# A change to a kernel

A Trainium2 kernel in raw Bass. Each change is traced through the code before it is run; then its result is given, and at the end why.

## The inputs

From the reference program:

~~~python
D_MODEL = 1024
BATCH = 1
SEQ = 1024
DEPTH = 1
DEC_BATCH = 8
DEC_SEQ = 16
PAST_LEN = 1024
CHUNK = 64
Q_BLOCK = 2 * CHUNK
N_HEADS = 16
HEAD_DIM = D_MODEL // N_HEADS
ATT_W = N_HEADS * HEAD_DIM
D_RNN = D_MODEL
RNN_BLOCKS = 16
RNN_BW = D_RNN // RNN_BLOCKS
CONV_W = 4
RG_C = 8.0
D_FF = ((8 * D_MODEL // 3 + 255) // 256) * 256
N_BRANCH = 2
N_MOD = 9
MACARON_W = 0.5
EPS = 1e-6
FGT_BIAS_INIT = 3.0
IN_COLS = 2 * D_RNN + 3 * ATT_W + N_HEADS + N_BRANCH * D_MODEL
IN_SPLITS = (D_RNN, 2 * D_RNN, 2 * D_RNN + ATT_W, 2 * D_RNN + 2 * ATT_W, 2 * D_RNN + 3 * ATT_W, 2 * D_RNN + 3 * ATT_W + N_HEADS, 2 * D_RNN + 3 * ATT_W + N_HEADS + D_MODEL)
kernel_name = 'hybrid_rglru_fox_macaron_stream_step'
~~~

The reference program's inputs, by name, type and shape:

~~~text
x_prompt: float32 [1, 1024, 1024]
x_sample: float32 [8, 16, 1024]
cache_k: float32 [1, 8, 1024, 16, 64]
cache_v: float32 [1, 8, 1024, 16, 64]
cache_logf: float32 [1, 8, 1024, 16]
state_conv: float32 [1, 8, 3, 1024]
state_rglru: float32 [1, 8, 1024]
c_prompt: float32 [1, 1024]
c_sample: float32 [8, 1024]
w_ada: float32 [1, 1024, 9216]
b_ada: float32 [1, 9216]
ffn1_norm: float32 [1, 1024]
ffn1_w1: float32 [1, 1024, 2816]
ffn1_w3: float32 [1, 1024, 2816]
ffn1_w2: float32 [1, 2816, 1024]
mix_norm: float32 [1, 1024]
w_in: float32 [1, 1024, 7184]
b_fgt: float32 [1, 16]
conv_w: float32 [1, 4, 1024]
conv_b: float32 [1, 1024]
rg_wa: float32 [1, 16, 64, 64]
rg_ba: float32 [1, 1024]
rg_wx: float32 [1, 16, 64, 64]
rg_bx: float32 [1, 1024]
rg_lam: float32 [1, 1024]
w_br_rnn: float32 [1, 1024, 1024]
w_br_att: float32 [1, 1024, 1024]
w_out: float32 [1, 1024, 1024]
ffn2_norm: float32 [1, 1024]
ffn2_w1: float32 [1, 1024, 2816]
ffn2_w3: float32 [1, 1024, 2816]
ffn2_w2: float32 [1, 2816, 1024]
final_norm: float32 [1024]
w_ada_f: float32 [1024, 2048]
b_ada_f: float32 [2048]
~~~

## The kernel

This version passes the check below. Parts that the changes do not touch are left out, as marked.

~~~python
import numpy as np
from contextlib import ExitStack
import concourse.bass as bass
from concourse import mybir
F32 = mybir.dt.float32
F32R = mybir.dt.float32r
ALU = mybir.AluOpType
ACT = mybir.ActivationFunctionType
AX = mybir.AxisListType
D = 1024
TP, SB, ST = 1024, 8, 16
TS = SB * ST
T = TP + TS
PAST = 1024
H, HD = 16, 64
KT = D // 128
CH = 384
NC = T // CH
CP = TP - (NC - 1) * CH
DFF = 2816
FF_PAIRS = DFF // 256
NMOD = 11
NSEQ = 1 + SB
# ... lines 24 to 26 left out
CREDIT = 4
ds = bass.ds
def tokens_of(chunk):
    return slice(chunk * CH, (chunk + 1) * CH)
# ... lines 31 to 33 left out
def program(nc, ctx, a, o):
    def sb(stack, name, shape, dt=F32):
        return stack.enter_context(nc.sbuf_tensor(name, shape, dt))
    S = {}
    def sem(name):
        if name not in S:
            S[name] = ctx.enter_context(nc.semaphore(name))
        return S[name]
    psum = ctx.enter_context(nc.psum_tensor("psum", [128, 8 * 512], F32))
    ps = [psum[:, 512 * n:512 * n + 512] for n in range(8)]
# ... lines 44 to 49 stand in the diff
    w_hi = [sb(ctx, f"w_hi{n}", [128, 2048], F32R) for n in range(2)]
    w_lo = [sb(ctx, f"w_lo{n}", [128, 2048], F32R) for n in range(2)]
    mods = sb(ctx, "mods", [128, NMOD, KT, NSEQ])
    params = sb(ctx, "params", [128, 88 + 96])
    ident = sb(ctx, "ident", [128, 128])
    ones = sb(ctx, "ones", [128, 128])
    eps_col = sb(ctx, "eps_col", [128, 1])
# ... lines 57 to 78 left out
    x = sb(xs, "x", [128, KT, T])
    setup = ExitStack()
    x_rows = [sb(setup, f"x_rows{n}", [128, D]) for n in range(2)]
    vec_rows = [sb(setup, "vec_rows0", [88, 128]), sb(setup, "vec_rows1", [96, 128])]
    c_rows = sb(setup, "c_rows", [NSEQ, D])
    cT = sb(setup, "cT", [128, KT, NSEQ])
    mod_rows = [sb(setup, f"mod_rows{n}", [NSEQ, 512]) for n in range(2)]
    state_rows = [sb(setup, "h0_rows", [SB * KT, 128])] + [sb(setup, f"conv_rows{n}", [96, 128]) for n in range(2)]
    wfl_raw = sb(setup, "wfl_raw", [128, KT, H])
# ... lines 88 to 97 stand in the diff
    gated = [sb(ffnf, f"gated{n}", [128, CH]) for n in range(2)]
    u_f = [sb(ffnf, f"u_f{n}", [128, CH]) for n in range(2)]
# ... lines 100 to 107 stand in the diff
    projf = ExitStack()
    st = [sb(projf, f"st{n}", [128, T]) for n in range(2)]
    tok = [sb(projf, f"tok{n}", [128, 3, 128]) for n in range(2)]
    lft = sb(projf, "lft", [128, T // 128, H])
    rnnf = ExitStack()
    PAD = CONV_W - 1
    XP = PAD + TP
    xpad = [sb(rnnf, f"xpad{n}", [128, XP + SB * (PAD + ST)]) for n in range(2)]
    xc = [sb(rnnf, f"xc{n}", [128, T]) for n in range(2)]
    rt = [sb(rnnf, f"rt{n}", [128, T]) for n in range(2)]
    it = [sb(rnnf, f"it{n}", [128, T]) for n in range(2)]
    gl = [sb(rnnf, f"gl{n}", [128, T]) for n in range(2)]
    bd = sb(rnnf, "bd", [128, 4, 128])
# ... lines 121 to 154 left out
    o_rows = sb(satf, "o_rows", [128, 128])
    satf.close()
# ... lines 157 to 163 stand in the diff
    zf.close()
    CONSTS = 4
    NORMS_BEFORE = 3
    B_FFN1 = 0
    B_PROJ = B_FFN1 + 3 * FF_PAIRS
    N_PROJ = 28
    B_BRR = B_PROJ + N_PROJ
    B_BRA = B_BRR + 4
    B_OUT = B_BRA + 4
    B_FFN2 = B_OUT + 4
    FFN_SLOTS = [(0, 1, 2, 3), (1, 2, 0, 3), (0, 2, 1, 3)]
    PROJ_SLOTS = [(0, 1, 2, 3), (1, 2, 0, 2), (0, 2, 1, 3), (1, 2, 2, 3), (0, 2, 0, 3), (1, 2, 1, 3), (0, 2, 0, 2)]
    BRR_SLOTS = [(0, 1, 2, 3), (1, 2, 1, 3), (0, 2, 0, 3), (1, 2, 1, 2)]
    PAIR_SLOTS = [(0, 2, 0, 2), (1, 2, 1, 2)]
    FFN1_RAWS = (0, 0)
    PROJ_RAWS = (FFN1_RAWS[0] + 2 * FF_PAIRS, FFN1_RAWS[1] + FF_PAIRS)
    BRR_RAWS = (PROJ_RAWS[0] + 16, PROJ_RAWS[1] + 12)
    BRA_RAWS = (BRR_RAWS[0] + 2, BRR_RAWS[1] + 2)
    OUT_RAWS = (BRA_RAWS[0] + 2, BRA_RAWS[1] + 2)
    FFN2_RAWS = (OUT_RAWS[0] + 2, OUT_RAWS[1] + 2)
    def load_block(eng, block, slot, source):
        raw, ago, _, _ = slot
        eng.wait_ge(sem("w_lo_done"), block - ago + 1 + CREDIT)
        eng.dma_start(w_raw[raw][:].rearrange("p (k n) -> p k n", n=source.shape[-1]), source).then_inc(
            sem(f"w_raw_loaded{raw}"), 16)
    def split_hi(eng, block, slot, loads_before):
        raw, _, st, ago = slot
        eng.wait_ge(sem(f"w_raw_loaded{raw}"), 16 * (loads_before + 1))
        eng.wait_ge(sem("w_used"), block - ago + 1 + CREDIT)
        eng.activation(w_hi[st][:], w_raw[raw][:], ACT.Copy).then_inc(sem("w_hi_done"), 1)
    def split_lo(eng, block, slot):
        raw, _, st, _ = slot
        eng.wait_ge(sem("w_hi_done"), block + 1)
        eng.tensor_tensor(w_lo[st][:], w_raw[raw][:], w_hi[st][:].bitcast(F32), ALU.subtract).then_inc(
            sem("w_lo_done"), 1)
    def wait_block(eng, block):
        eng.wait_ge(sem("w_lo_done"), block + 1 + CREDIT)
    def mm3(eng, out, whi, wlo, ahi, alo, first, last, opens=None):
# ... lines 202 to 204 left out
        eng.matmul(out, whi, alo, start=False, stop=False)
        return eng.matmul(out, wlo, ahi, start=False, stop=last)
# ... lines 207 to 210 left out
    def kview(w):
        return w.rearrange("(k p) n -> p k n", p=128)
# ... lines 213 to 222 left out
    COL_XR, COL_GR, COL_Q, COL_K, COL_V, COL_FL = (D * n for n in range(6))
    COL_GA, COL_GB = COL_FL + H, COL_FL + H + D
# ... lines 225 to 251 left out
    def setup_sync(eng):
        for n in range(2):
            rows = (["b_ada", "b_ada_f"], ["ffn1_norm", "mix_norm", "ffn2_norm", "final_norm", "conv_w",
                                           "conv_b", "rg_ba", "rg_bx", "rg_lam"])[n]
            at = 0
# ... lines 257 to 282 left out
        eng.dma_start(wfl_raw[:], kview(a["w_in"][0])[:, :, COL_FL:COL_FL + H]).then_inc(sem("fl_loaded"), 16)
# ... lines 284 to 286 left out
        for h in range(16, ADA_HALVES):
            view, at = (w_ada_v, h) if h < 18 else (w_adaf_v, h - 18)
            load_ada(h, h % 4, view[:, :, 512 * at:512 * at + 512])
        eng.wait_ge(sem("bank7_moved"), 3)
        eng.dma_start(past_dram[:, 0:PAST], past_rows[:].rearrange("p k n -> p (k n)")).then_inc(sem("past_stored"), 16)
# ... lines 292 to 323 left out
        eng.affine_select(out=ident[:], in_=ident[:], compare_op=ALU.not_equal, fill=1.0, base=0,
                          pattern=[[-1, 128]], channel_multiplier=1).then_inc(sem("const"), 1)
        eng.memset(mask_f[:], 0.0).then_inc(sem("const"), 1)
        eng.wait_ge(sem("const"), CONSTS + 1)
        eng.affine_select(out=mask_f[:], in_=mask_f[:], compare_op=ALU.is_ge, fill=MASKED, base=0,
                          pattern=[[-1, 128]], channel_multiplier=1).then_inc(sem("const"), 1)
# ... lines 330 to 332 left out
        eng.affine_select(out=mask_f[0:ST, :].rearrange("p (h q) -> p h q", q=ST),
                          in_=mask_f[0:ST, :].rearrange("p (h q) -> p h q", q=ST), compare_op=ALU.not_equal,
                          fill=1.0, base=0, pattern=[[0, 8], [-1, ST]], channel_multiplier=1).then_inc(sem("const"), 1)
    def setup_tensor(eng):
        eng.sem_inc(sem("w_used"), CREDIT - 1)
# ... lines 338 to 351 left out
                eng.wait_ge(sem("x_moved"), tile * 2 + half + 1)
# ... lines 353 to 385 left out
        for half in range(2):
# ... lines 387 to 394 left out
    def setup_vector(eng):
        eng.sem_inc(sem("x_moved"), CREDIT)
# ... lines 397 to 405 left out
                                ps[2 * slot + half][:].rearrange("p (k n) -> p k n", k=4)).then_inc(sem("x_moved"), 1)
# ... lines 407 to 428 left out
        for half in range(2):
            eng.wait_ge(sem("states_turned"), half + 2)
            eng.wait_ge(sem("bank7_moved"), half + 1)
            minus_sums(eng, past_f[:, 512 * half:512 * half + 512], ps[7], past_f[:, 511:512] if half else 0.0).then_inc(sem("bank7_moved"), 1)
# ... lines 433 to 436 left out
        eng.tensor_tensor(wfl_lo[:], wfl_raw[:], wfl_hi[:].bitcast(F32), ALU.subtract).then_inc(sem("fl_w_lo"), 1)
        log1p_vector(eng, [t[:] for t in lam_t], "lam", 2)
        eng.tensor_scalar(lam_t[1][:], params[:, G_LAM:G_LAM + KT], -1.0, 0.0, ALU.mult, ALU.max).then_inc(sem("lam_dve"), 1)
        eng.wait_ge(sem("lam_dve"), LOG1P_STEPS + 1)
        eng.tensor_tensor(lam_t[0][:], lam_t[0][:], lam_t[1][:], ALU.add).then_inc(sem("lam_dve"), 1)
        eng.wait_ge(sem("lam_dve"), LOG1P_STEPS + 2)
        eng.tensor_scalar(sp4[:], lam_t[0][:], 4.0, None, ALU.mult).then_inc(sem("lam_dve"), 1)
# ... lines 444 to 448 left out
        for m, g in ((1, G_FFN1), (4, G_MIX), (7, G_FFN2), (10, G_FINAL)):
            eng.scalar_tensor_tensor(mods[:, m], mods[:, m], 1.0,
                                     params[:, g:g + KT].unsqueeze(2).to_broadcast([128, KT, NSEQ]),
                                     ALU.add, ALU.mult).then_inc(sem("mod_final"), 1)
        for m, half in ((2, 0.5), (5, 1.0), (8, 0.5)):
# ... lines 454 to 514 stand in the diff
        w1v, w3v = kview(w1), kview(w3)
        with eng.Fori(0, FF_PAIRS) as i:
            b = block0 + i * 3
            load_block(eng, b, FFN_SLOTS[0], w1v[:, :, ds(i * 256, 256)])
            load_block(eng, b + 1, FFN_SLOTS[1], w3v[:, :, ds(i * 256, 256)])
            load_block(eng, b + 2, FFN_SLOTS[2],
# ... lines 521 to 527 stand in the diff
                    n = 2 * c + t
                    g = it * 6 + n
                    eng.wait_ge(sem("u_free"), g - 2 + 1 + CREDIT)
                    if t == 0:
                        eng.wait_ge(sem("h_lo"), NC * (0, 2)[f] + c + 1)
                    if n == 0:
                        wait_block(eng, block0 + i * 3 + 1)
                    for which, bank in ((0, 2 * (n % 2)), (1, 2 * (n % 2) + 1)):
                        whi, wlo = wcols(FFN_SLOTS[which][2], t)
                        for k in range(KT):
                            opens = sem("w_used") if (n, which, k) == (0, 0, 0) else None
                            last = mm3(eng, ps[bank][:, 0:CH], whi[k], wlo[k], acts_hi[:, k, tokens_of(c)],
                                       acts_lo[:, k, tokens_of(c)], k == 0, k == KT - 1, opens)
                        if (n, which) == (5, 0):
                            last.then_inc(sem("w_used"), 1)
                    last.then_inc(sem("a_full"), 1)
            wait_block(eng, block0 + i * 3 + 2)
            h2 = w_hi[FFN_SLOTS[2][2]][:].rearrange("p (t n) -> p t n", t=2)
            l2 = w_lo[FFN_SLOTS[2][2]][:].rearrange("p (t n) -> p t n", t=2)
            for c in range(NC):
                eng.wait_ge(sem("u_lo_done"), it * 6 + 2 * c + 2)
                for d in range(KT):
                    eng.wait_ge(sem("y_free"), it * 24 + c * 8 + d - 4 + 1 + CREDIT)
                    for t in range(2):
                        opens = sem("w_used") if (c, d, t) == (0, 0, 0) else None
                        last = mm3(eng, ps[4 + d % 4][:, 0:CH], h2[:, t, 128 * d:128 * d + 128],
# ... lines 554 to 567 stand in the diff
                eng.wait_ge(sem("a_full"), g + 1)
                eng.wait_ge(sem("u_free"), g - 2 + 1 + CREDIT)
# ... lines 570 to 586 stand in the diff
            it = f * FF_PAIRS + i
            for n in range(6):
                g = it * 6 + n
# ... lines 590 to 592 left out
                eng.tensor_tensor(u_f[n % 2][:], ps[2 * (n % 2) + 1][:, 0:CH], gated[n % 2][:],
                                  ALU.mult).then_inc(sem("u_free"), 1)
# ... lines 595 to 599 left out
    def add_gated(eng, bank, xt, d, c, gate, done, step):
        cp = CH if c < NC - 1 else CP
        t0 = c * CH
        if c == NC - 1:
            eng.tensor_tensor(s_tmp[d % 2][:], bank[:, CP:CH].rearrange("p (s t) -> p s t", s=SB),
                              mods[:, gate, d, 1:NSEQ].unsqueeze(2).to_broadcast([128, SB, ST]),
                              ALU.mult).then_inc(sem("s_gated"), 1)
        last = eng.scalar_tensor_tensor(xt[:, d, t0:t0 + cp], bank[:, 0:cp], mods[:, gate, d, 0:1],
                                        xt[:, d, t0:t0 + cp], ALU.mult, ALU.add)
        if c == NC - 1:
            eng.wait_ge(sem("s_gated"), step + 1)
            xs_ = xt[:, d, TP:T].rearrange("p (s t) -> p s t", s=SB)
# ... lines 612 to 678 stand in the diff
            eng.wait_ge(sem("y_even"), tile + 1)
            eng.wait_ge(sem("y_odd"), tile + 1)
            dst = yp[tile] if tile < TP // 128 else o["y_sample"].rearrange("s t d -> (s t) d")
            eng.dma_start(dst, y_rows[tile % 2][:]).then_inc(sem(f"y_stored{tile % 2}"), 16)
# ... lines 683 to 685 left out
    COLS = (COL_XR, COL_GR, COL_Q, COL_K, COL_V, COL_GA, COL_GB)
    XR, GR, Q, K, V, GA, GB = range(7)
    ST_BEFORE = {Q: 0, K: 1, V: 2, GA: 2, GB: 3}
    TOK_BEFORE = (0, 0, 1, 1, 3, 2)
    FL_STEPS = LOG1P_STEPS + 5
# ... lines 691 to 718 stand in the diff
                           acts_lo[:, k, tokens_of(c)], k == 0, k == KT - 1)
            last.then_inc(sem("fl_full"), 1)
        def body(i, first):
            for j in range(7):
                for n in range(6):
# ... lines 724 to 729 stand in the diff
                        e = i * 12 + (j - V) * 6 + n
                        if (j, n) == (V, 0):
                            eng.wait_ge(sem("ri_moved"), i * 12 + 12 + 2)
                        eng.wait_ge(sem("tok_moved"), e + 1)
                        for m in range(3):
                            last = eng.transpose(ps[6 + n % 2][:, 128 * m:128 * m + 128],
                                                 st[t][:, CH * c + 128 * m:CH * c + 128 * m + 128], ident[:])
                        last.then_inc(sem("tok_turned"), 1)
                    if n == 0:
                        wait_block(eng, B_PROJ + i * 7 + j)
                    whi, wlo = wcols(PROJ_SLOTS[j][2], t)
                    for k in range(KT):
                        last = mm3(eng, ps[n][:, 0:CH], whi[k], wlo[k], acts_hi[:, k, tokens_of(c)],
                                   acts_lo[:, k, tokens_of(c)], k == 0, k == KT - 1,
                                   sem("w_used") if (n, k) == (0, 0) else None)
                    last.then_inc(sem("proj_full"), 1)
                    if j == GR and first and n == 5:
                        logf_turn(eng)
                    if j == Q:
                        if n == 0:
                            eng.wait_ge(sem("bd_loaded"), i * 64 + 64)
                            if first:
                                eng.wait_ge(sem("lft_ready"), 1)
                            eng.wait_ge(sem("tok_moved"), i * 12 + 2)
                        if c == 0:
                            eng.wait_ge(sem("conv_ready"), i * 2 + t + 1)
                        for kind in range(2):
                            eng.wait_ge(sem("ri_moved"), i * 12 + 2 * n + kind + 1)
                            eng.matmul(ps[6 + kind][:, 0:CH], bd[:, 2 * kind + t, :], xc[t][:, tokens_of(c)],
                                       start=True, stop=True).then_inc(sem("ri_full"), 1)
        body(0, True)
        with eng.Fori(1, N_IT) as i:
            body(i, False)
    def logf_turn(eng):
        eng.wait_ge(sem("fl_done"), 1)
        eng.wait_ge(sem("fl_z"), 3)
        for m in range(T // 128):
# ... lines 767 to 773 stand in the diff
            eng.wait_ge(sem("fl_full"), c + 1)
            eng.activation(it[1][0:H, tokens_of(c)], ps[3 + c][0:H, 0:CH], ACT.Identity,
                           bias=b_fgt_col[:]).then_inc(sem("fl_z"), 1)
        eng.wait_ge(sem("fl_z"), 3)
        eng.activation(rt[0][0:H, :], it[1][0:H, :], ACT.Abs).then_inc(sem("fl_act"), 1)
        eng.wait_ge(sem("fl_act"), 1)
        eng.activation(rt[0][0:H, :], rt[0][0:H, :], ACT.Exp, scale=-1.0).then_inc(sem("fl_act"), 1)
        log1p_scalar(eng, rt[1][0:H, :], "fl")
        def body(i, first):
            for j in range(7):
                for n in range(6):
# ... lines 785 to 804 left out
                    else:
# ... lines 806 to 808 left out
                        eng.activation(st[t][:, tokens_of(c)], bank, func,
                                       scale=HD ** -0.5 if j == Q else 1.0).then_inc(sem("proj_free"), 1)
# ... lines 811 to 847 left out
    def gates(eng, i, n, first):
# ... lines 849 to 852 left out
        for kind, buf in ((0, rt), (1, it)):
            eng.wait_ge(sem("ri_full"), i * 12 + 2 * n + kind + 1)
            eng.activation(buf[t][:, tokens_of(c)], ps[6 + kind][:, 0:CH], ACT.Sigmoid,
                           bias=gate_p[:, t, kind:kind + 1]).then_inc(sem("ri_moved"), 1)
# ... lines 857 to 872 left out
    class Steps:
        def __init__(self, eng, name, base):
            self.eng, self.sem, self.base, self.n = eng, sem(name), base, 0
        def done(self, instruction):
# ... lines 877 to 881 left out
    def proj_vector(eng):
        eng.sem_inc(sem("rnn_done"), 2)
        eng.wait_ge(sem("x_spilled"), 16)
        eng.wait_ge(sem("h_lo"), 2 * NC)
        eng.memset(bd[:], 0.0).then_inc(sem("bd_clear"), 1)
# ... lines 887 to 892 left out
        def body(i, first):
# ... lines 894 to 952 left out
    def brr_sync(eng):
# ... lines 954 to 981 left out
        eng.dma_start(past_dram[:, PAST:PAST + ST], new_f[:]).then_inc(sem("past_stored"), 16)
        eng.wait_ge(sem("state_out_ready"), 2)
        cp = o["conv_prompt"][0, 0]
# ... lines 985 to 1004 left out
                               sem("w_used") if (n, k) == (0, 0) else None)
# ... lines 1006 to 1026 left out
        for half in range(2):
# ... lines 1028 to 1055 left out
        eng.wait_ge(sem("past_stored"), 32)
# ... lines 1057 to 1069 left out
    def att_tensor(eng):
# ... lines 1071 to 1075 left out
        with eng.Fori(0, PAIRS) as i:
# ... lines 1077 to 1091 left out
            def turn(k):
                hh, qi = k // 8, k % 8
                eng.wait_ge(sem("pa_exp"), i * 16 + k + 1)
                eng.wait_ge(sem("pa_c4"), i * 16 + k + 1)
                for kb in range(qi + 1):
                    if kb == 4:
                        eng.wait_ge(sem("pa_c5"), i * 8 + 4 * hh + qi - 4 + 1)
                    last = eng.transpose(ps[4 + kb // 4][:, 128 * (kb % 4):128 * (kb % 4) + 128],
                                         pr[k % 4][:, 128 * kb:128 * kb + 128], ident[:])
                    if kb == min(3, qi):
                        last.then_inc(sem("pa_t4"), 1)
                if qi >= 4:
                    last.then_inc(sem("pa_t5"), 1)
# ... lines 1105 to 1138 left out
    def att_scalar(eng):
        eng.sem_inc(sem("pa_c4"), 1)
        split_head_hi(eng, 0, 0, 0)
        def body(i, last):
            def exp(k):
                keys = 128 * (k % 8 + 1)
                eng.wait_ge(sem("pa_neg"), i * 16 + k + 1)
                eng.activation(pr[k % 4][:, 0:keys], pr[k % 4][:, 0:keys], ACT.Exp, bias=stat[:, k % 4, 1:2],
                               accum_out=stat[:, k % 4, 2:3]).then_inc(sem("pa_exp"), 1)
            exp(0)
            for k in range(STEPS):
                if k + 1 < STEPS:
                    exp(k + 1)
                cols = 128 * min(4, k % 8 + 1)
                eng.wait_ge(sem("pa_t4"), i * 16 + k + 1)
                eng.wait_ge(sem("pa_pv"), i * 16 + k - 1 + 16)
                eng.activation(pT[k % 2][:, 0:cols], ps[4][:, 0:cols], ACT.Copy).then_inc(sem("pa_c4"), 1)
                if k == 1:
                    split_head_hi(eng, i, i * 2 + 1, 1)
                if k == 9 and not last:
                    split_head_hi(eng, i, i * 2 + 2, 0)
# ... lines 1160 to 1162 left out
    def att_gpsimd(eng):
        eng.sem_inc(sem("pa_split"), 1)
        def body(i, hh):
            hd = i * 2 + hh
            eng.wait_ge(sem("pa_hi"), hd + 1)
            eng.tensor_tensor(k_lo[hh][:], kf[:], k_hi[hh][:].bitcast(F32), ALU.subtract).then_inc(sem("pa_k_lo"), 1)
            eng.wait_ge(sem("pa_k_lo"), hd + 1)
            low = slice(64, 128)
            eng.tensor_tensor(q_hl[hh][low, :], qf[low, :], q_hl[hh][low, :].bitcast(F32), ALU.subtract).then_inc(sem("pa_split"), 1)
# ... lines 1172 to 1224 left out
    def sat_sync(eng):
# ... lines 1226 to 1229 left out
        def keys(b, g):
# ... lines 1231 to 1234 left out
            for half in range(2):
                src = q_dram[512 * g:512 * g + 512, :].rearrange("(p two d) t -> two d p t", two=2, d=HD)[half]
# ... lines 1237 to 1260 left out
    def sat_tensor(eng):
# ... lines 1262 to 1264 left out
        def scores(b, g, turn_last):
            u = b * 2 + g
            base = 1536 * g
            def turn(p):
                for bk, name in enumerate(("sa_kev6", "sa_kev7")):
                    eng.wait_ge(sem(name), u * 4 + p + 1)
                    for m in range(4):
                        last = eng.transpose(ps[6 + bk][:, 128 * m:128 * m + 128],
                                             kc[g][:, 4 * bk + m, 128 * p:128 * p + 128], ident[:])
                    last.then_inc(sem(("sa_kt6", "sa_kt7")[bk]), 1)
# ... lines 1275 to 1295 left out
        def finish(b, g):
            u = b * 2 + g
            base = 1536 * g
# ... lines 1299 to 1329 left out
    def sat_scalar(eng):
        eng.sem_inc(sem("sa_kev6"), 1)
        def stage(vb, vg, ub, ug):
# ... lines 1333 to 1343 left out
            if ub is not None:
                u = ub * 2 + ug
                base = 1536 * ug
# ... lines 1347 to 1357 left out
    def sat_vector(eng):
# ... lines 1359 to 1363 left out
        def stage(vb, vg, ub, ug, wb):
# ... lines 1365 to 1385 left out
            if ub is not None:
                base = 1536 * ug
# ... lines 1388 to 1422 left out
    def merge_sync(eng):
        eng.wait_ge(sem("sa_out"), UNITS + 2)
        def gate(q):
            tile, c = q // 3, q % 3
            if q >= 2:
                eng.wait_ge(sem("m_free"), q - 1)
            eng.dma_start(gb_t[q % 2][:], gb_dram[128 * tile:128 * tile + 128, tokens_of(c)]).then_inc(sem(f"gate_loaded{q % 2}"), 16)
# ... lines 1430 to 1433 left out
        load_block(eng, B_BRA + 2, PAIR_SLOTS[0], pair_block("w_br_att")(2))
        eng.dma_start(x[:].rearrange("p k t -> p (k t)"), x_dram).then_inc(sem("x_again"), 16)
        for q in range(2, 24):
            gate(q)
            if q == 6:
                load_block(eng, B_BRA + 3, PAIR_SLOTS[1], pair_block("w_br_att")(3))
            if q in (12, 18):
                j = q // 6 - 2
# ... lines 1442 to 1451 stand in the diff
                        eng.wait_ge(sem("m_free"), 24)
                        if t == 0:
                            eng.wait_ge(sem("z_lo"), 8 * c + 8)
                    elif j == 0:
# ... lines 1456 to 1469 stand in the diff
    def merge_scalar(eng):
        for j in range(1, 4):
            pair_split(eng, B_BRA, j)
        pair_split(eng, B_OUT, 0)
        eng.wait_ge(sem("m_free"), 24)
        eng.wait_ge(sem("m_full"), 24)
        for c in range(NC):
            for d in range(KT):
                eng.activation(acts_hi[:, d, tokens_of(c)], zt[d][:, tokens_of(c)], ACT.Copy).then_inc(sem("z_hi"), 1)
# ... lines 1479 to 1485 left out
    def merge_vector(eng):
        for q in range(24):
# ... lines 1488 to 1493 left out
            eng.tensor_tensor(gb_t[q % 2][:], ps[n][:, 0:CH], gb_t[q % 2][:], ALU.mult).then_inc(sem("m_step"), 1)
            eng.wait_ge(sem("m_step"), q + 1)
            z_ = zt[tile][:, tokens_of(c)]
            eng.tensor_tensor(z_, z_, gb_t[q % 2][:], ALU.add).then_inc(sem("m_free"), 1)
        for c in range(NC):
            for d in range(KT):
                eng.wait_ge(sem("z_hi"), 8 * c + d + 1)
                eng.tensor_tensor(acts_lo[:, d, tokens_of(c)], zt[d][:, tokens_of(c)],
# ... lines 1502 to 1518 stand in the diff
        setup_sync(eng)
        ffn_sync(eng, 0)
# ... lines 1521 to 1526 left out
        ffn_sync(eng, 1)
        final_sync(eng)
# ... lines 1529 to 1536 stand in the diff
        pair_split(eng, B_BRA, 0)
# ... lines 1538 to 1543 stand in the diff
    @block.gpsimd
    def _(eng):
# ... lines 1546 to 1549 left out
        split_lo(eng, B_BRA, PAIR_SLOTS[0])
        att_gpsimd(eng)
        merge_gpsimd(eng)
        ffn_gpsimd(eng, 1)
# ... lines 1554 to 1568 stand in the diff
    def _(eng):
        setup_vector(eng)
        norm_vector(eng, 0)
        ffn_vector(eng, 0)
        norm_vector(eng, 1)
# ... lines 1574 to 1603 left out
~~~

## The check

Each version is built for the chip and then run in the instruction-level simulator with its race detector on. The run must end, and the outputs must be finite and agree with the reference within bounds. A version can fail by a data race, a semaphore race, a deadlock, NaN or inf, wrong values, a read of memory that it has not written, or a refusal by the build. The simulator fills memory that was never written with NaN and refuses most reads of bytes that still belong to an earlier tile.

## Change 1, to the kernel above

~~~diff
--- before.py
+++ after.py
@@ -44,6 +44,10 @@
     adaf = ExitStack()
     ada_w = [sb(adaf, f"ada_w{n}", [128, KT, 512]) for n in range(4)]
     adaf.close()
+    normf = ExitStack()
+    sq = sb(normf, "sq", [128, KT, T])
+    h_f = sb(normf, "h_f", [128, KT, T])
+    normf.close()
     acts_hi = sb(ctx, "acts_hi", [128, KT, T], F32R)
     acts_lo = sb(ctx, "acts_lo", [128, KT, T], F32R)
     w_raw = [sb(ctx, f"w_raw{n}", [128, 2048]) for n in range(2)]
@@ -88,10 +92,6 @@
     mask_f = sb(setup, "mask_f", [128, 128])
     past_rows = sb(setup, "past_rows", [128, PAST // 128, SB * H])
     setup.close()
-    normf = ExitStack()
-    xn = [sb(normf, f"xn{n}", [128, KT, CH]) for n in range(2)]
-    inv = sb(normf, "inv", [128, CH])
-    normf.close()
     ffnf = ExitStack()
     u_hi = sb(ffnf, "u_hi", [128, 2, T], F32R)
     u_lo = sb(ffnf, "u_lo", [128, 2, T], F32R)
@@ -100,8 +100,6 @@
     s_tmp = [sb(ffnf, f"s_tmp{n}", [128, SB, ST]) for n in range(2)]
     ffnf.close()
     finalf = ExitStack()
-    xf = sb(finalf, "xf", [128, KT, CH])
-    inv_f = sb(finalf, "inv_f", [128, CH])
     y_rows = [sb(finalf, f"y_rows{n}", [128, D]) for n in range(2)]
     finalf.close()
     xs.close()
@@ -157,7 +155,7 @@
     zf = ExitStack()
     zt = [sb(zf, f"z{n}", [128, T]) for n in range(3)]
     gb_t = [sb(zf, "gb_t0", [128, CH])]
-    zpad = sb(zf, "zpad", [128, 4096 - 3 * T - CH])
+    sb(zf, "z_gap", [128, 4096 - 3 * T - CH])
     x2 = sb(zf, "x_again", [128, KT, T])
     zt += [sb(zf, f"z{n}", [128, T]) for n in range(3, KT)]
     gb_t.append(sb(zf, "gb_t1", [128, CH]))
@@ -454,61 +452,69 @@
             eng.tensor_scalar(mods[:, m], mods[:, m], 1.0, half, ALU.add, ALU.mult).then_inc(sem("mod_final"), 1)
     def seq_bc(mod, k0=0, k1=KT):
         return mods[:, mod, k0:k1, 1:NSEQ].unsqueeze(3).to_broadcast([128, k1 - k0, SB, ST])
-    def norm_tensor(eng, n):
-        for c in range(NC):
-            g = NC * n + c
-            eng.wait_ge(sem("sq_ready"), g + 1)
-            if c >= 2:
-                eng.wait_ge(sem("rms_ready"), g - 1)
-            for k in range(KT):
-                last = eng.matmul(ps[6 + c % 2][:, 0:CH], ones[:], xn[c % 2][:, k, :], start=(k == 0), stop=(k == KT - 1))
-            last.then_inc(sem("ss_ready"), 1)
-    def norm_scalar(eng, n, x_ready):
-        for c in range(NC):
-            g = NC * n + c
-            if c == 0:
-                x_ready(eng)
-            if c >= 2:
-                eng.wait_ge(sem("h_lo"), g - 1)
-            eng.activation(xn[c % 2][:], x[:, :, tokens_of(c)], ACT.Square).then_inc(sem("sq_ready"), 1)
-            if c >= 1:
-                norm_hi(eng, g - 1, c - 1)
-        norm_hi(eng, NC * n + NC - 1, NC - 1)
-    def norm_hi(eng, g, c):
-        eng.wait_ge(sem("ss_ready"), g + 1)
-        if g >= 1:
-            eng.wait_ge(sem("x_normed"), g)
-        eng.activation(inv[:], ps[6 + c % 2][:, 0:CH], ACT.Sqrt, scale=1.0 / D, bias=eps_col[:]).then_inc(sem("rms_ready"), 1)
-        eng.wait_ge(sem("h_ready"), g + 1)
-        eng.activation(acts_hi[:, :, tokens_of(c)], xn[c % 2][:], ACT.Copy).then_inc(sem("h_hi"), 1)
-    def norm_vector(eng, n):
-        mod = (0, 3, 6)[n]
-        if n == 0:
-            eng.wait_ge(sem("mod_final"), 7)
-        for c in range(NC):
-            g = NC * n + c
-            h = xn[c % 2]
-            eng.wait_ge(sem("rms_ready"), g + 1)
-            eng.reciprocal(inv[:], inv[:]).then_inc(sem("inv_ready"), 1)
-            eng.wait_ge(sem("inv_ready"), g + 1)
-            eng.tensor_tensor(h[:], x[:, :, tokens_of(c)], inv[:].unsqueeze(1).to_broadcast([128, KT, CH]),
-                              ALU.mult).then_inc(sem("x_normed"), 1)
-            eng.wait_ge(sem("x_normed"), g + 1)
-            scale_shift(eng, h, c, mod, mod + 1, n)
-            eng.wait_ge(sem("h_hi"), g + 1)
-            eng.tensor_tensor(acts_lo[:, :, tokens_of(c)], h[:], acts_hi[:, :, tokens_of(c)].bitcast(F32),
-                              ALU.subtract).then_inc(sem("h_lo"), 1)
-    def scale_shift(eng, h, c, shift, scale, n):
+    STAT_BANKS = [(6, 7, 4), (0, 1, 2), (6, 7, 4), (0, 1, 2)]
+    def stats(n, c):
+        return ps[STAT_BANKS[n][c]][:, 0:CH]
+    def norm_square(eng, n, c):
+        eng.activation(sq[:, :, tokens_of(c)], x[:, :, tokens_of(c)], ACT.Square).then_inc(sem("sq_ready"), 1)
+    def norm_sum(eng, n, c):
+        eng.wait_ge(sem("sq_ready"), NC * n + c + 1)
+        for k in range(KT):
+            last = eng.matmul(stats(n, c), ones[:], sq[:, k, tokens_of(c)], start=(k == 0), stop=(k == KT - 1))
+        last.then_inc(sem("ss_ready"), 1)
+    def norm_root(eng, n, c):
+        eng.wait_ge(sem("ss_ready"), NC * n + c + 1)
+        eng.activation(stats(n, c), stats(n, c), ACT.Sqrt, scale=1.0 / D, bias=eps_col[:]).then_inc(sem("rms_ready"), 1)
+    def norm_inverse(eng, n, c):
+        eng.wait_ge(sem("rms_ready"), NC * n + c + 1)
+        eng.reciprocal(stats(n, c), stats(n, c)).then_inc(sem("inv_ready"), 1)
+    def norm_scale(eng, n, c):
+        g = NC * n + c
+        h = h_f[:, :, tokens_of(c)]
+        shift, scale = ((0, 1), (3, 4), (6, 7), (9, 10))[n]
+        eng.wait_ge(sem("inv_ready"), g + 1)
+        eng.tensor_tensor(h, x[:, :, tokens_of(c)], stats(n, c).unsqueeze(1).to_broadcast([128, KT, CH]),
+                          ALU.mult).then_inc(sem("x_normed"), 1)
+        eng.wait_ge(sem("x_normed"), g + 1)
         cp = CH if c < NC - 1 else CP
         if c == NC - 1:
-            hs = h[:, :, CP:CH].rearrange("p k (s t) -> p k s t", s=SB)
+            hs = h_f[:, :, TP:T].rearrange("p k (s t) -> p k s t", s=SB)
             eng.tensor_tensor(hs, hs, seq_bc(scale), ALU.mult).then_inc(sem("mod_step"), 1)
             eng.wait_ge(sem("mod_step"), n + 1)
             eng.tensor_tensor(hs, hs, seq_bc(shift), ALU.add)
         for k in range(KT):
-            last = eng.tensor_scalar(h[:, k, 0:cp], h[:, k, 0:cp], mods[:, scale, k, 0:1], mods[:, shift, k, 0:1],
-                                     ALU.mult, ALU.add)
+            hp = h_f[:, k, CH * c:CH * c + cp]
+            last = eng.tensor_scalar(hp, hp, mods[:, scale, k, 0:1], mods[:, shift, k, 0:1], ALU.mult, ALU.add)
         last.then_inc(sem("h_ready"), 1)
+    def norm_hi(eng, n, c):
+        eng.wait_ge(sem("h_ready"), NC * n + c + 1)
+        eng.activation(acts_hi[:, :, tokens_of(c)], h_f[:, :, tokens_of(c)], ACT.Copy).then_inc(sem("h_hi"), 1)
+    def norm_lo(eng, n, c):
+        eng.wait_ge(sem("h_hi"), NC * n + c + 1)
+        eng.tensor_tensor(acts_lo[:, :, tokens_of(c)], h_f[:, :, tokens_of(c)],
+                          acts_hi[:, :, tokens_of(c)].bitcast(F32), ALU.subtract).then_inc(sem("h_lo"), 1)
+    def norm_scalar(eng, n, x_ready):
+        for c in range(NC):
+            x_ready(eng, c)
+            norm_square(eng, n, c)
+            if c >= 1:
+                norm_root(eng, n, c - 1)
+        if n < 3:
+            norm_hi(eng, n, 0)
+        norm_root(eng, n, 2)
+        if n < 3:
+            norm_hi(eng, n, 1)
+            norm_hi(eng, n, 2)
+    def norm_vector(eng, n):
+        norm_inverse(eng, n, 0)
+        norm_scale(eng, n, 0)
+        norm_inverse(eng, n, 1)
+        norm_lo(eng, n, 0)
+        norm_scale(eng, n, 1)
+        norm_inverse(eng, n, 2)
+        norm_lo(eng, n, 1)
+        norm_scale(eng, n, 2)
+        norm_lo(eng, n, 2)
     def ffn_sync(eng, f):
         w1, w3, w2 = (a[f"ffn{f + 1}_w{n}"][0] for n in (1, 3, 2))
         block0 = (B_FFN1, B_FFN2)[f]
@@ -521,7 +527,7 @@
                        w2[ds(i * 256, 256), :].rearrange("(t p) n -> p t n", p=128))
     def ffn_tensor(eng, f):
         block0 = (B_FFN1, B_FFN2)[f]
-        with eng.Fori(0, FF_PAIRS) as i:
+        def body(i, last_step):
             it = f * FF_PAIRS + i
             for c in range(NC):
                 for t in range(2):
@@ -554,14 +560,22 @@
                                    l2[:, t, 128 * d:128 * d + 128], u_hi[:, t, tokens_of(c)],
                                    u_lo[:, t, tokens_of(c)], t == 0, t == 1, opens)
                     last.then_inc(sem("b_full"), 1)
+                if last_step and c >= 1:
+                    if c == 1:
+                        eng.wait_ge(sem("u_free"), it * 6 + 6 + CREDIT)
+                    norm_sum(eng, 2 * f + 1, c - 1)
+        with eng.Fori(0, FF_PAIRS - 1) as i:
+            body(i, False)
+        body(FF_PAIRS - 1, True)
+        if f == 0:
+            norm_sum(eng, 1, NC - 1)
+    def ffn_split_hi(eng, f, i, j):
+        block0, raws = ((B_FFN1, FFN1_RAWS), (B_FFN2, FFN2_RAWS))[f]
+        split_hi(eng, block0 + i * 3 + j, FFN_SLOTS[j], (raws[0] + i * 2, raws[1] + i, raws[0] + i * 2 + 1)[j])
     def ffn_scalar(eng, f):
-        block0, raws = ((B_FFN1, FFN1_RAWS), (B_FFN2, FFN2_RAWS))[f]
-        eng.wait_ge(sem("h_lo"), NC * (0, 2)[f] + NC)
-        with eng.Fori(0, FF_PAIRS) as i:
+        def body(i, last_step):
             it = f * FF_PAIRS + i
-            split_hi(eng, block0 + i * 3, FFN_SLOTS[0], raws[0] + i * 2)
-            split_hi(eng, block0 + i * 3 + 1, FFN_SLOTS[1], raws[1] + i)
-            split_hi(eng, block0 + i * 3 + 2, FFN_SLOTS[2], raws[0] + i * 2 + 1)
+            ffn_split_hi(eng, f, i, 2)
             for n in range(6):
                 c, t = n // 2, n % 2
                 g = it * 6 + n
@@ -570,17 +584,30 @@
                 eng.activation(gated[n % 2][:], ps[2 * (n % 2)][:, 0:CH], ACT.Silu).then_inc(sem("gated_ready"), 1)
                 eng.wait_ge(sem("u_free"), g + 1 + CREDIT)
                 eng.activation(u_hi[:, t, tokens_of(c)], u_f[n % 2][:], ACT.Copy).then_inc(sem("u_hi_done"), 1)
+            if not last_step:
+                ffn_split_hi(eng, f, i + 1, 0)
+                ffn_split_hi(eng, f, i + 1, 1)
+        with eng.Fori(0, FF_PAIRS - 1) as i:
+            body(i, False)
+        body(FF_PAIRS - 1, True)
     def ffn_gpsimd(eng, f):
         block0 = (B_FFN1, B_FFN2)[f]
-        with eng.Fori(0, FF_PAIRS) as i:
+        def body(i, last_step):
             it = f * FF_PAIRS + i
-            for j in range(3):
-                split_lo(eng, block0 + i * 3 + j, FFN_SLOTS[j])
+            split_lo(eng, block0 + i * 3 + 2, FFN_SLOTS[2])
             for n in range(6):
                 c, t = n // 2, n % 2
                 eng.wait_ge(sem("u_hi_done"), it * 6 + n + 1)
                 eng.tensor_tensor(u_lo[:, t, tokens_of(c)], u_f[n % 2][:], u_hi[:, t, tokens_of(c)].bitcast(F32),
                                   ALU.subtract).then_inc(sem("u_lo_done"), 1)
+            if not last_step:
+                for j in range(2):
+                    split_lo(eng, block0 + (i + 1) * 3 + j, FFN_SLOTS[j])
+        for j in range(2):
+            split_lo(eng, block0 + j, FFN_SLOTS[j])
+        with eng.Fori(0, FF_PAIRS - 1) as i:
+            body(i, False)
+        body(FF_PAIRS - 1, True)
     def ffn_vector(eng, f):
         gate = (2, 8)[f]
         with eng.Fori(0, FF_PAIRS) as i:
@@ -612,67 +639,45 @@
             last = eng.tensor_tensor(xs_, xs_, s_tmp[d % 2][:], ALU.add)
         last.then_inc(sem(done), 1)
     def final_tensor(eng):
-        for c in range(NC):
-            g = NC * NORMS_BEFORE + c
-            eng.wait_ge(sem("sq_ready"), g + 1)
-            for k in range(KT):
-                last = eng.matmul(ps[6][:, 0:CH], ones[:], xf[:, k, :], start=(k == 0), stop=(k == KT - 1))
-            last.then_inc(sem("ss_ready"), 1)
-            eng.wait_ge(sem("h_ready"), g + 1)
+        def turn(c):
+            eng.wait_ge(sem("h_ready"), NC * NORMS_BEFORE + c + 1)
             for m in range(3):
                 tile = 3 * c + m
                 for half in range(2):
                     n = 2 * tile + half
                     if tile >= 2:
                         eng.wait_ge(sem(("y_even", "y_odd")[half]), tile - 1)
+                    elif tile == 0 and half == 0:
+                        eng.wait_ge(sem("y_free"), 2 * FF_PAIRS * 24 + CREDIT)
                     for k in range(4):
-                        last = eng.transpose(ps[n % 4][:, 128 * k:128 * k + 128],
-                                             xf[:, 4 * half + k, 128 * m:128 * m + 128], ident[:])
+                        last = eng.transpose(ps[4 + n % 4][:, 128 * k:128 * k + 128],
+                                             h_f[:, 4 * half + k, 128 * tile:128 * tile + 128], ident[:])
                     last.then_inc(sem("y_turned"), 1)
+        norm_sum(eng, NORMS_BEFORE, NC - 1)
+        for c in range(NC):
+            turn(c)
     def final_scalar(eng):
-        for c in range(NC):
-            g = NC * NORMS_BEFORE + c
-            if c == 0:
-                eng.wait_ge(sem("y_free"), 2 * FF_PAIRS * 24 + CREDIT)
-            if c >= 1:
-                eng.wait_ge(sem("y_turned"), 6 * c)
-            eng.activation(xf[:], x[:, :, tokens_of(c)], ACT.Square).then_inc(sem("sq_ready"), 1)
-            eng.wait_ge(sem("ss_ready"), g + 1)
-            eng.activation(inv_f[:], ps[6][:, 0:CH], ACT.Sqrt, scale=1.0 / D, bias=eps_col[:]).then_inc(sem("rms_ready"), 1)
-            for m in range(3):
-                tile = 3 * c + m
-                n = 2 * tile + 1
-                eng.wait_ge(sem("y_turned"), n + 1)
-                if tile >= 2:
-                    eng.wait_ge(sem(f"y_stored{tile % 2}"), 16 * (tile // 2))
-                eng.activation(y_rows[tile % 2][:, 512:1024], ps[n % 4][:], ACT.Copy).then_inc(sem("y_odd"), 1)
+        norm_scalar(eng, NORMS_BEFORE, x_after_ffn2)
+        for tile in range(T // 128):
+            n = 2 * tile + 1
+            eng.wait_ge(sem("y_turned"), n + 1)
+            if tile >= 2:
+                eng.wait_ge(sem(f"y_stored{tile % 2}"), 16 * (tile // 2))
+            eng.activation(y_rows[tile % 2][:, 512:1024], ps[4 + n % 4][:], ACT.Copy).then_inc(sem("y_odd"), 1)
     def final_vector(eng):
-        for c in range(NC):
-            g = NC * NORMS_BEFORE + c
-            eng.wait_ge(sem("rms_ready"), g + 1)
-            eng.reciprocal(inv_f[:], inv_f[:]).then_inc(sem("inv_ready"), 1)
-            eng.wait_ge(sem("inv_ready"), g + 1)
-            eng.tensor_tensor(xf[:], x[:, :, tokens_of(c)], inv_f[:].unsqueeze(1).to_broadcast([128, KT, CH]),
-                              ALU.mult).then_inc(sem("x_normed"), 1)
-            eng.wait_ge(sem("x_normed"), g + 1)
-            cp = CH if c < NC - 1 else CP
-            if c == NC - 1:
-                hs = xf[:, :, CP:CH].rearrange("p k (s t) -> p k s t", s=SB)
-                eng.tensor_tensor(hs, hs, seq_bc(10), ALU.mult).then_inc(sem("mod_step"), 1)
-                eng.wait_ge(sem("mod_step"), NORMS_BEFORE + 1)
-                eng.tensor_tensor(hs, hs, seq_bc(9), ALU.add)
-            for k in range(KT):
-                last = eng.tensor_scalar(xf[:, k, 0:cp], xf[:, k, 0:cp], mods[:, 10, k, 0:1], mods[:, 9, k, 0:1],
-                                         ALU.mult, ALU.add)
-            last.then_inc(sem("h_ready"), 1)
-            for m in range(3):
-                tile = 3 * c + m
+        def copy_out(c):
+            for tile in range(3 * c, 3 * c + 3):
                 n = 2 * tile
                 eng.wait_ge(sem("y_turned"), n + 1)
                 if tile >= 2:
                     eng.wait_ge(sem(f"y_stored{tile % 2}"), 16 * (tile // 2))
-                last = eng.tensor_copy(y_rows[tile % 2][:, 0:512], ps[n % 4][:])
-                last.then_inc(sem("y_even"), 1)
+                eng.tensor_copy(y_rows[tile % 2][:, 0:512], ps[4 + n % 4][:]).then_inc(sem("y_even"), 1)
+        for c in range(NC):
+            norm_inverse(eng, NORMS_BEFORE, c)
+            norm_scale(eng, NORMS_BEFORE, c)
+            if c >= 1:
+                copy_out(c - 1)
+        copy_out(NC - 1)
     def final_sync(eng):
         yp = o["y_prompt"][0].rearrange("(m p) d -> m p d", p=128)
         for tile in range(T // 128):
@@ -691,28 +696,32 @@
     def x_samples(t):
         return xpad[t][:, XP:].rearrange("p (s j) -> p s j", s=SB)
     def proj_sync(eng):
+        w_in_v = kview(a["w_in"][0])
+        def load(i, j):
+            load_block(eng, B_PROJ + i * 7 + j, PROJ_SLOTS[j], w_in_v[:, :, ds(i * 256 + COLS[j], 256)])
+        def load_gates(i):
+            for n, name in enumerate(("rg_wa", "rg_wx")):
+                for half in range(2):
+                    src = a[name][0].rearrange("(n two) i j -> two i n j", two=2)[half]
+                    eng.dma_start(bd[64 * half:64 * half + 64, 2 * n:2 * n + 2, 64 * half:64 * half + 64],
+                                  src[:, ds(i * 2, 2), :]).then_inc(sem("bd_loaded"), 16)
+        load(0, 0)
+        load(0, 1)
         eng.wait_ge(sem("y_free"), FF_PAIRS * 24 + CREDIT)
         eng.dma_start(x_dram, x[:].rearrange("p k t -> p (k t)")).then_inc(sem("x_spilled"), 16)
-        w_in_v = kview(a["w_in"][0])
-        def body(i, first):
-            for j in range(7):
-                load_block(eng, B_PROJ + i * 7 + j, PROJ_SLOTS[j], w_in_v[:, :, ds(i * 256 + COLS[j], 256)])
-                if j == 0:
-                    if first:
-                        eng.wait_ge(sem("bd_clear"), 1)
-                    else:
-                        eng.wait_ge(sem("ri_full"), i * 12)
-                    for n, name in enumerate(("rg_wa", "rg_wx")):
-                        for half in range(2):
-                            src = a[name][0].rearrange("(n two) i j -> two i n j", two=2)[half]
-                            eng.dma_start(bd[64 * half:64 * half + 64, 2 * n:2 * n + 2, 64 * half:64 * half + 64],
-                                          src[:, ds(i * 2, 2), :]).then_inc(sem("bd_loaded"), 16)
-        body(0, True)
+        eng.wait_ge(sem("bd_clear"), 1)
+        load_gates(0)
+        for j in range(2, 7):
+            load(0, j)
         with eng.Fori(1, N_IT) as i:
-            body(i, False)
+            load(i, 0)
+            eng.wait_ge(sem("ri_full"), i * 12)
+            load_gates(i)
+            for j in range(1, 7):
+                load(i, j)
     def proj_tensor(eng):
         eng.wait_ge(sem("fl_w_lo"), 1)
-        for c in range(NC):
+        def forget(c):
             eng.wait_ge(sem("h_lo"), NC + c + 1)
             for k in range(KT):
                 last = mm3(eng, ps[3 + c][0:H, 0:CH], wfl_hi[:, k, :], wfl_lo[:, k, :], acts_hi[:, k, tokens_of(c)],
@@ -724,6 +733,8 @@
                     t, c = n // 3, n % 3
                     g = i * 42 + j * 6 + n
                     eng.wait_ge(sem("proj_free"), g + 1)
+                    if first and j == XR and n < NC:
+                        forget(n)
                     if first and (j, n) == (XR, 3):
                         eng.wait_ge(sem("fl_z"), 3)
                     if j in (V, GA):
@@ -767,7 +778,6 @@
             last = eng.transpose(ps[7][:, H * m:H * m + H], it[1][0:H, 128 * m:128 * m + 128], ident[0:H, 0:H])
         last.then_inc(sem("lf_turned"), 1)
     def proj_scalar(eng):
-        split_hi(eng, B_PROJ, PROJ_SLOTS[0], PROJ_RAWS[0])
         eng.wait_ge(sem("x_spilled"), 16)
         eng.wait_ge(sem("h_lo"), 2 * NC)
         for c in range(NC):
@@ -1442,10 +1452,13 @@
                 load_block(eng, B_OUT + j, PAIR_SLOTS[j], pair_block("w_out")(j))
         for j in (2, 3):
             load_block(eng, B_OUT + j, PAIR_SLOTS[j % 2], pair_block("w_out")(j))
+    def out_bank(at):
+        return at % 2 * 3 + at // 2
     def merge_tensor(eng):
-        for block0, base, done in ((B_BRA, 0, "m_free"), (B_OUT, 24, "o_free")):
+        for block0, done in ((B_BRA, "m_free"), (B_OUT, "o_free")):
             for j in range(4):
-                for n in range(6):
+                for at in range(6):
+                    n = out_bank(at) if (block0, j) == (B_OUT, 3) else at
                     t, c = n // 3, n % 3
                     q = 6 * j + n
                     if block0 == B_OUT and j == 0:
@@ -1456,14 +1469,18 @@
                         eng.wait_ge(sem("sa_out"), UNITS + 2)
                     else:
                         eng.wait_ge(sem(done), q - 6 + 1)
-                    if n == 0:
+                    if at == 0:
                         wait_block(eng, block0 + j)
                     whi, wlo = wcols(PAIR_SLOTS[j % 2][2], t)
                     for k in range(KT):
                         last = mm3(eng, ps[n][:, 0:CH], whi[k], wlo[k], acts_hi[:, k, tokens_of(c)],
                                    acts_lo[:, k, tokens_of(c)], k == 0, k == KT - 1,
-                                   sem("w_used") if (n, k) == (0, 0) else None)
+                                   sem("w_used") if (at, k) == (0, 0) else None)
                     last.then_inc(sem("m_full"), 1)
+                    if (block0, j) == (B_OUT, 3) and at in (3, 5):
+                        norm_sum(eng, 2, at // 2 - 1)
+        eng.wait_ge(sem("o_free"), 23)
+        norm_sum(eng, 2, 2)
     def pair_split(eng, block0, j):
         raw = PAIR_SLOTS[j % 2][0]
         split_hi(eng, block0 + j, PAIR_SLOTS[j % 2], {B_BRA: BRA_RAWS, B_OUT: OUT_RAWS}[block0][raw] + j // 2)
@@ -1502,17 +1519,28 @@
                                   acts_hi[:, d, tokens_of(c)].bitcast(F32), ALU.subtract).then_inc(sem("z_lo"), 1)
         eng.wait_ge(sem("x_again"), 16)
         for q in range(24):
-            d, c, n = q // 3, q % 3, q % 6
+            n = out_bank(q % 6) if q >= 18 else q % 6
+            d, c = q // 6 * 2 + n // 3, n % 3
             eng.wait_ge(sem("m_full"), 24 + q + 1)
             add_gated(eng, ps[n], x, d, c, 5, "o_free", FF_PAIRS * KT + d)
-    def x_set_up(eng):
-        eng.wait_ge(sem("x_moved"), 2 * (T // 128) + CREDIT)
-        eng.wait_ge(sem("mod_final"), 7)
-        eng.wait_ge(sem("past_stored"), 16)
-    def x_after_ffn1(eng):
-        eng.wait_ge(sem("y_free"), FF_PAIRS * 24 + CREDIT)
-    def x_after_mixer(eng):
-        eng.wait_ge(sem("o_free"), 24)
+    def x_set_up(eng, c):
+        if c == 0:
+            eng.wait_ge(sem("x_moved"), 2 * (T // 128) + CREDIT)
+            eng.wait_ge(sem("mod_final"), 7)
+            eng.wait_ge(sem("past_stored"), 16)
+    def x_after_ffn(f, c):
+        return ((f + 1) * FF_PAIRS - 1) * 24 + (c + 1) * 8 + CREDIT
+    def x_after_ffn1(eng, c):
+        eng.wait_ge(sem("y_free"), x_after_ffn(0, c))
+    def x_after_mixer(eng, c):
+        eng.wait_ge(sem("o_free"), 18 + 2 * (c + 1))
+    def x_after_ffn2(eng, c):
+        eng.wait_ge(sem("y_free"), x_after_ffn(1, c))
+    def ffn_blocks_ahead(eng, f):
+        if f == 1:
+            eng.wait_ge(sem("z_lo"), NC * KT)
+        ffn_split_hi(eng, f, 0, 0)
+        ffn_split_hi(eng, f, 0, 1)
     block = ctx.enter_context(nc.Block())
     @block.sync
     def _(eng):
@@ -1529,8 +1557,10 @@
     @block.scalar
     def _(eng):
         setup_scalar(eng)
+        ffn_blocks_ahead(eng, 0)
         norm_scalar(eng, 0, x_set_up)
         ffn_scalar(eng, 0)
+        split_hi(eng, B_PROJ, PROJ_SLOTS[0], PROJ_RAWS[0])
         norm_scalar(eng, 1, x_after_ffn1)
         proj_scalar(eng)
         brr_scalar(eng)
@@ -1538,6 +1568,7 @@
         att_scalar(eng)
         sat_scalar(eng)
         merge_scalar(eng)
+        ffn_blocks_ahead(eng, 1)
         norm_scalar(eng, 2, x_after_mixer)
         ffn_scalar(eng, 1)
         final_scalar(eng)
@@ -1554,15 +1585,14 @@
     @block.tensor
     def _(eng):
         setup_tensor(eng)
-        norm_tensor(eng, 0)
+        for c in range(NC):
+            norm_sum(eng, 0, c)
         ffn_tensor(eng, 0)
-        norm_tensor(eng, 1)
         proj_tensor(eng)
         brr_tensor(eng)
         att_tensor(eng)
         sat_tensor(eng)
         merge_tensor(eng)
-        norm_tensor(eng, 2)
         ffn_tensor(eng, 1)
         final_tensor(eng)
     @block.vector
~~~

### Trace

1. Hunks in order.
- `sq` and `h_f` open at the base where `adaf` closed, which is also the base of `acts_hi` and `acts_lo`.
- `xn`, `inv`, `xf` and `inv_f` go, and `y_rows` moves to the start of `finalf`. `zpad` loses its Python name.
- The norm functions are rewritten, with statistics kept in PSUM banks (6,7,4) or (0,1,2).
- The FFN bodies peel their last trip. `norm_sum` enters it, and two weight blocks are split one step ahead.
- The final stage uses `h_f` and banks 4 to 7. `proj_sync` loads two blocks earlier, and `forget(c)` moves inside XR.
- The last w_out block runs in `out_bank` order. The `x_ready` waits become per chunk.

2. Addresses. `sq` is 8*1152*4 = 36864 bytes, as are `h_f`, `acts_hi` and `acts_lo`. So `sq` lies exactly on `acts_hi` and `h_f` exactly on `acts_lo`. The `ada_w` tiles cover 65536 bytes and `w_raw` starts at 73728, so early weight work does not touch `ada_w`. The first `sq` write waits for `mod_final` 7, whose four plus three increments include m=10, made from the last ada halves.

3. Does any norm overwrite its own data? For chunk c, `norm_hi` overwrites `sq` after `h_ready`. That follows `inv_ready`, `rms_ready` and `ss_ready`, so the sum has been read. `norm_lo` reads `h_f` and writes `acts_lo` element for element at the same address, after `h_hi`. The fp32 `tensor_tensor` streams at 1x according to the Trainium skill (VectorE perf modes), so the split-port overlap hazard is absent and exact overlap is harmless.

4. Norm handshake. ScalarE runs square0, square1, root0, square2, root1, hi0, root2, hi1, hi2. VectorE runs inv0, scale0, inv1, lo0, scale1, inv2, lo1, scale2, lo2. lo0 needs hi0, which needs scale0. inv1 needs root1, which is before hi0. inv2 needs root2, after hi0. There is no cycle.

5. Operand rules. Sqrt and reciprocal work in place on fp32 PSUM. `norm_scale` has one SBUF and one PSUM tensor. GpSimd touches none of these. Each chunk has its own bank, so engines meet in a bank only through `ss_ready`, `rms_ready` and `inv_ready`.

6. Norm 0 uses banks 6, 7, 4. FFN1 up uses 0 to 3. The first down matmul writes bank 4 with only the credit on `y_free`, but it waits `u_lo_done` 2. That needs `u_f` from VectorE, whose queue has passed all of `norm_vector(0)`. The setup drains of these banks are partly left out; `mod_final` 7, `past_stored` 16 and `x_moved` cover the visible ones.

7. Norm 1 starts inside FFN1. Can `square` overwrite `acts_hi` still read by up matmuls? `x_after_ffn(0,0)` = 10*24+8+4 = 252. The eight adds of chunk 0 follow `b_full`, and on TensorE those matmuls follow all six up groups of the last trip. The skill's TensorE page says MATMULs complete in program order, so the reads are over. Thresholds 260 and 268 cover chunks 1 and 2.
Bank 0 was an up bank. `u_free >= 10*6+6+4` = 70 says all six products are done, so banks 0 to 3 have been read.
PE order is down0, down1, sum0, down2, sum1, sum2. square0 needs only down0, square1 down1, square2 down2, so there is no cycle.

8. FFN weights ahead. `w_used` after block b opens is b+4. Block 0 waits 2 and block 1 waits 3; the initial value is 3. Block 2 waits 4, block 0 opening. In a middle trip, at the end of i=4: block 15 waits 17 (block 13 opened by the `(5,0)` increment), and block 16 waits 18 (block 14 opened by the first down matmul, which needs `w_lo_done` for 14 and `u_lo_done`, both earlier). Next trip's block 17 waits 19, block 15 opening, which needs splits 15 and 16, already made. The last trip omits the look-ahead. GpSimd order is 0,1,2,3,4,... and matches `w_hi_done`. Raw counts 2i, i, 2i+1 are kept.

9. Projection. The early split of B_PROJ waits for block B_PROJ-2 opening and for `load(0,0)`, which now precedes the `y_free` wait, so this closes. `load_gates(0)` follows `bd_clear`; later gates still wait `ri_full`. In XR, `forget(0)` waits `h_lo` 4, after VectorE's `norm_scale(1,0)`, so bank 0 is free for n=0; n=1 and n=2 follow `h_lo` 5 and 6. Banks 3 to 5 were drained before that. n=3 waits `fl_z` 3, reached after the three forgets.
Could the `proj_free` wait before `forget(0)` hang? Its initial credit is in left-out lines. Nothing printed puts it behind `fl_full`, but this is unproved.

10. The reordered w_out block. `out_bank` gives 0,3,1,4,2,5, so chunks are 0,0,1,1,2,2. PE waits `o_free` q-5, where bank n's j=2 reader is number 13+n, which is exact. VectorE recomputes the same n; d is 6,7,6,7,6,7. For chunk 2 it meets d=6 then 7, so `s_gated` counts 88+d+1 hold.
`o_free` 20, 22, 24 mark both groups of a chunk consumed, so writing `sq` over that `acts_hi` chunk is safe. sum0 after at=3 uses bank 6 and sum1 bank 7. sum2 uses bank 4, read as the 22nd add, and waits 23.

11. Does looking ahead into FFN2 block this? Split B_FFN2+1 waits for block B_OUT+3 opening, at at=0, before the first `norm_sum`. Its raw load needs only w_out splits. The wait `z_lo` 24 means the z tiles have been read before slot 2 is written; where slot 2 lies is left out, but `z_gap` keeps the layout.

12. Final stage. Sums use banks 0, 1, 2 after `u_free` 136. Transposes use 4 to 7 after `y_free` 532. Tile 2 returns to banks 4 and 5 after `y_even`/`y_odd` 1, and tile 8 after 7. `y_rows` take 8192 bytes over `u_hi`'s 9216, and are written only after transposes that follow every down matmul. `copy_out(0)` tile 2 needs tile 0 stored, hence ScalarE's odd copy after root2. Root2 needs sum2, issued before the turns, so nothing circles. The mods (9,10) and `mod_step` 4 agree with the old code.

13. The removed waits remain covered: `mod_final` reaches VectorE through `rms_ready`, and `h_lo` reaches ScalarE's gate work through `a_full`. No fault was found. The riskiest new access is `sq` written over `acts_hi` during the last FFN and w_out steps, closed by `eng.wait_ge(sem("y_free"), x_after_ffn(0, c))` and the `o_free` wait. What remains open is the hidden `proj_free` credit and slot 2 placement. The forecast is a pass.

Verdict before the run: it passes the check (chance of passing: 83 in 100).

### Result

The version passed the check.

## Why change 1 passed

A near version deadlocked:

~~~text
DeadlockException: Deadlock detected!
simulate(): machine quiescent with 40 timeline(s) still parked — deadlock:
  core 0 I-10816: parked on SemWait { wait: SyncWait { sync_type: semaphore, id: 227, ant_name: Some("b_full"), wait_mode: sem_ge_reg, wait_value: None, wait_reg: Some("DVE_tmp_10813") }, receive_overhead_ns: 7 }
  core 0 I-187: parked on SemWait { wait: SyncWait { sync_type: semaphore, id: 118, ant_name: Some("y_free"), wait_mode: sem_ge_imm, wait_value: Some(268), wait_reg: None }, receive_overhead_ns: 0 }
[cut]
~~~

From that version to this one:

~~~diff
--- before.py
+++ after.py
@@ -697,23 +697,27 @@
         return xpad[t][:, XP:].rearrange("p (s j) -> p s j", s=SB)
     def proj_sync(eng):
+        w_in_v = kview(a["w_in"][0])
+        def load(i, j):
+            load_block(eng, B_PROJ + i * 7 + j, PROJ_SLOTS[j], w_in_v[:, :, ds(i * 256 + COLS[j], 256)])
+        def load_gates(i):
+            for n, name in enumerate(("rg_wa", "rg_wx")):
+                for half in range(2):
+                    src = a[name][0].rearrange("(n two) i j -> two i n j", two=2)[half]
+                    eng.dma_start(bd[64 * half:64 * half + 64, 2 * n:2 * n + 2, 64 * half:64 * half + 64],
+                                  src[:, ds(i * 2, 2), :]).then_inc(sem("bd_loaded"), 16)
+        load(0, 0)
+        load(0, 1)
         eng.wait_ge(sem("y_free"), FF_PAIRS * 24 + CREDIT)
         eng.dma_start(x_dram, x[:].rearrange("p k t -> p (k t)")).then_inc(sem("x_spilled"), 16)
-        w_in_v = kview(a["w_in"][0])
-        def body(i, first):
-            for j in range(7):
-                load_block(eng, B_PROJ + i * 7 + j, PROJ_SLOTS[j], w_in_v[:, :, ds(i * 256 + COLS[j], 256)])
-                if j == 0:
-                    if first:
-                        eng.wait_ge(sem("bd_clear"), 1)
-                    else:
-                        eng.wait_ge(sem("ri_full"), i * 12)
-                    for n, name in enumerate(("rg_wa", "rg_wx")):
-                        for half in range(2):
-                            src = a[name][0].rearrange("(n two) i j -> two i n j", two=2)[half]
-                            eng.dma_start(bd[64 * half:64 * half + 64, 2 * n:2 * n + 2, 64 * half:64 * half + 64],
-                                          src[:, ds(i * 2, 2), :]).then_inc(sem("bd_loaded"), 16)
-        body(0, True)
+        eng.wait_ge(sem("bd_clear"), 1)
+        load_gates(0)
+        for j in range(2, 7):
+            load(0, j)
         with eng.Fori(1, N_IT) as i:
-            body(i, False)
+            load(i, 0)
+            eng.wait_ge(sem("ri_full"), i * 12)
+            load_gates(i)
+            for j in range(1, 7):
+                load(i, j)
     def proj_tensor(eng):
         eng.wait_ge(sem("fl_w_lo"), 1)
~~~

The easiest place to break is the FFN1-to-projection boundary. ScalarE now runs `split_hi(eng, B_PROJ, PROJ_SLOTS[0], PROJ_RAWS[0])` before `norm_scalar(eng, 1, x_after_ffn1)`. TensorE places `norm_sum(eng, 2 * f + 1, c - 1)` ahead of the chunk 2 down products. `load(0, 0)`, issued before SyncE's `y_free` wait, keeps this right. It waits only for `w_lo_done` 33-1+1+4 = 37, which the last FFN1 split supplies.

In the near version SyncE first waited for `y_free` 11*24+4 = 268, the value on which I-187 is parked, and loaded B_PROJ afterwards. The cycle was:
- The load waited for the chunk 2 adds.
- Those adds waited on `b_full`, where the DVE register wait I-10816 is parked (likely these adds; the message gives no value).
- The chunk 2 products stood behind `norm_sum(1, 0)`, which waits on `sq_ready`.
- The square stood behind ScalarE's split, which waits for `w_raw_loaded0`, hence the load.

The deciding rule comes from the code and the message: each engine runs its own stream in order, so a wait holds everything queued behind it. Moving the load above the wait removes one edge of that cycle.

The trace in hindsight. The forecast was right. Step 9 decided it: "`load(0,0)`, which now precedes the `y_free` wait, so this closes" is the protecting fact. It did not spell out the cycle. Step 7 listed the down products, sums and squares without the split ahead of square0, so its "no cycle" holds only together with step 9. Recounted: 252, 260, 268, `u_free` 70 and 136, `o_free` 20, 22, 24 and the 22nd add, `y_free` 532, and the `w_used` waits 17, 18, 19 all agree. Step 6's bank drains, step 9's `proj_free` credit and step 11's slot 2 placement rested on left-out lines. The simulator pass settles that they cause no failure there; it settles nothing about a chip.

To carry over. When a split or norm is moved ahead across a phase boundary, follow its input back to the queue that issues the DMA. Check that no wait before that DMA needs, directly or through other engines, work queued behind the moved step.
